# A change to a kernel

A Trainium2 kernel in Tile. Each change is traced through the code before it is run; then its result is given, and at the end why.

## The inputs

From the reference program:

~~~python
D_MODEL = 2048
BATCH = 1
SEQ = 512
DEPTH = 1
DEC_BATCH = 8
DEC_SEQ = 1
PAST_LEN = 4096
PAGE_SIZE = 128
HEAD_DIM = 64
ATTN_WIDTH = D_MODEL // 2
RWKV_WIDTH = D_MODEL - ATTN_WIDTH
N_Q_HEADS = ATTN_WIDTH // HEAD_DIM
N_KV_HEADS = N_Q_HEADS // 4
GQA_REP = N_Q_HEADS // N_KV_HEADS
KV_WIDTH = N_KV_HEADS * HEAD_DIM
N_RWKV_HEADS = RWKV_WIDTH // HEAD_DIM
WINDOW = 128
BLOCK = WINDOW
D_DECAY_LORA = max(32, int(round(1.8 * RWKV_WIDTH ** 0.5 / 32)) * 32)
D_ICLR_LORA = max(32, int(round(1.8 * RWKV_WIDTH ** 0.5 / 32)) * 32)
D_GATE_LORA = max(32, int(round(0.6 * RWKV_WIDTH ** 0.8 / 32)) * 32)
RWKV_PROJ = 3 * RWKV_WIDTH + D_DECAY_LORA + D_ICLR_LORA + D_GATE_LORA
QKV_COLS = ATTN_WIDTH + 2 * KV_WIDTH
IN_COLS = QKV_COLS + RWKV_PROJ
ATTN_SPLITS = (ATTN_WIDTH, ATTN_WIDTH + KV_WIDTH, QKV_COLS)
FFN_HIDDEN = ((8 * D_MODEL + 3 * 256 - 1) // (3 * 256)) * 256
RMS_EPS = 1e-5
GN_EPS = 64e-5
NEG_INF = -1e30
_drawn_inputs = setup_inputs
def setup_inputs(seed: int = 0) -> dict:
    key = jax.random.key(seed)
    ks = iter(jax.random.split(key, 40))
    f32 = jnp.float32
    nrm = lambda shape, s: jax.random.normal(next(ks), shape, f32) * s
    L = DEPTH
    n_buf = min(WINDOW, PAST_LEN)
    d = {}
    d["x_prompt"] = nrm((BATCH, SEQ, D_MODEL), 1.0)
    d["x_sample"] = nrm((DEC_BATCH, DEC_SEQ, D_MODEL), 1.0)
    d["cache_k"] = nrm((L, DEC_BATCH, n_buf, N_KV_HEADS, HEAD_DIM), 1.0)
    d["cache_v"] = nrm((L, DEC_BATCH, n_buf, N_KV_HEADS, HEAD_DIM), 1.0)
    d["state_wkv"] = nrm((L, DEC_BATCH, N_RWKV_HEADS, HEAD_DIM, HEAD_DIM), 0.5)
    d["state_shift"] = nrm((L, DEC_BATCH, RWKV_PROJ), 1.0)
    d["c_prompt"] = nrm((BATCH, D_MODEL), 1.0)
    d["c_sample"] = nrm((DEC_BATCH, D_MODEL), 1.0)
    d["w_ada"] = nrm((L, D_MODEL, 6 * D_MODEL), 0.5 * D_MODEL ** -0.5)
    d["b_ada"] = nrm((L, 6 * D_MODEL), 0.02)
    d["g_norm_mix"] = 1.0 + nrm((L, D_MODEL), 0.02)
    d["g_norm_ffn"] = 1.0 + nrm((L, D_MODEL), 0.02)
    d["w_in"] = nrm((L, D_MODEL, IN_COLS), D_MODEL ** -0.5)
    d["w_out"] = nrm((L, D_MODEL, D_MODEL), D_MODEL ** -0.5)
    d["attn_sinks"] = nrm((L, N_Q_HEADS), 1.0)
    d["mix_shift"] = jax.random.uniform(next(ks), (L, RWKV_PROJ), f32)
    d["decay_w0"] = jax.random.uniform(next(ks), (L, RWKV_WIDTH), f32, -5.0, 0.0)
    d["decay_up"] = nrm((L, D_DECAY_LORA, RWKV_WIDTH), 0.1)
    d["iclr_a0"] = nrm((L, RWKV_WIDTH), 0.1)
    d["iclr_up"] = nrm((L, D_ICLR_LORA, RWKV_WIDTH), 0.1)
    d["gate_up"] = nrm((L, D_GATE_LORA, RWKV_WIDTH), D_GATE_LORA ** -0.5)
    d["k_k"] = 0.85 + nrm((L, RWKV_WIDTH), 0.02)
    d["k_a"] = 1.0 + nrm((L, RWKV_WIDTH), 0.02)
    d["r_k"] = nrm((L, N_RWKV_HEADS, HEAD_DIM), 0.1)
    d["ln_x_w"] = 1.0 + nrm((L, RWKV_WIDTH), 0.02)
    d["ln_x_b"] = nrm((L, RWKV_WIDTH), 0.02)
    d["w_ffn_in"] = nrm((L, D_MODEL, 2 * FFN_HIDDEN), D_MODEL ** -0.5)
    d["w_ffn_out"] = nrm((L, FFN_HIDDEN, D_MODEL), FFN_HIDDEN ** -0.5)
    d["g_norm_final"] = 1.0 + nrm((D_MODEL,), 0.02)
    return d
def setup_inputs(seed=0):
    import zlib
    import numpy as np
    out = dict(_drawn_inputs(seed))
    spreads = {}
    factors = {'g_norm_ffn': 8.0,
     'attn_sinks': 13.001,
     'ln_x_w': 24.356,
     'ln_x_b': 24.229,
     'g_norm_final': 20.134,
     'r_k': 3.323}
    for name, (base, spread) in spreads.items():
        noise = np.random.default_rng([zlib.crc32(name.encode()), seed]).standard_normal(out[name].shape)
        drawn = base * np.exp(spread * noise) if base else spread * noise
        out[name] = jnp.asarray(drawn.astype(out[name].dtype))
    for name, factor in factors.items():
        out[name] = (out[name] * factor).astype(out[name].dtype)
    return out
~~~

## The kernel

This version passes the check below. Parts that the changes do not touch are left out, as marked.

~~~python
import math
from contextlib import ExitStack
import concourse.bass as bass
import concourse.tile as tile
from concourse import mybir
F32 = mybir.dt.float32
F32R = mybir.dt.float32r
AF = mybir.ActivationFunctionType
ALU = mybir.AluOpType
PSUM = bass.MemoryType.PSUM
DRAM = bass.MemoryType.DRAM
P = 128
KD = 16
T = 512
NS = 8
HB = 260
# ... lines 17 to 25 left out
class Paced:
    def __init__(self, kern, eng, per, base):
        self.kern, self.eng, self.per, self.base = kern, eng, per, base
    def __getattr__(self, name):
        f = getattr(self.eng, name)
        def call(out, *a, **kw):
# ... lines 32 to 48 stand in the diff
        self.sync = Paced(kern, nc.sync, 0, 0)
class Kern:
    def __init__(self, tc, I, O, upto="all"):
        self.tc, self.nc, self.I, self.O, self.upto = tc, tc.nc, I, O, upto
# ... lines 53 to 58 stand in the diff
        self.cat_out, self.cat_in = set(), 0
        self.psc = None
        self.squares = [None, None]
    def nm(self, s):
        self.n += 1
        return f"{s}_{self.n}"
    def unit(self, dram, place=None, pool=None, bufs=3):
        nc = self.nc
        n = dram.shape[-1]
        raw = self.w.tile([P, 512], F32, tag="raw", bufs=3, name=self.nm("raw"))
# ... lines 69 to 71 left out
        for eng in (nc.scalar, nc.vector):
# ... lines 73 to 75 left out
    def mm3(self, ps, m, wh, wl, aH, aL, k, first, last, halves=((0, 0), (1, 1))):
        nc = self.nc
        for i, (w, a) in enumerate(((wh, aH), (wh, aL), (wl, aH))):
            for h, bank in halves:
                nc.tensor.matmul(
                    ps[:m, bank, :HB], w, a[:, k, h, :],
                    start=first and i == 0, stop=last and i == 2, skip_group_check=True,
                )
    def main_tile(self, dram, aH, aL, ncol=128):
        ps = self.ps_m.tile([P, 2, 512], F32, tag="m", name=self.nm("pm"))
        for k in range(KD):
            if k % 4 == 0:
                wh, wl = self.unit(dram[:, k * ncol:(k + 4) * ncol])
            s = slice(k % 4 * ncol, (k % 4 + 1) * ncol)
            self.mm3(ps, ncol, wh[:, s], wl[:, s], aH, aL, k, k == 0, k == KD - 1)
            self.pump()
        return ps
    def spent(self, eng, us, more=0.0):
        t = max(self.free.get(eng, 0.0), self.done_at)
        self.free[eng] = t + us
        self.done_at = t + us + more
# ... lines 97 to 104 stand in the diff
            self.done_at = self.now()
            if next(job[0], "end") == "end":
                self.bg.remove(job)
            job[1] = self.done_at
    def start(self, gen):
        self.bg.append([gen, 0.0])
    def drain(self):
        while self.bg:
            self.pump()
    def split(self, H, L, src, ):
        nc = self.nc
        nc.scalar.copy(H, src)
        nc.vector.tensor_tensor(L, src, H.bitcast(F32), ALU.subtract)
    def aux(self, nm="pa"):
        return self.ps_a.tile([P, 512], F32, tag="a", bufs=2, name=self.nm(nm))
    def run(self):
        tc, nc, I = self.tc, self.nc, self.I
        R = dict(side="right")
        with ExitStack() as st:
            self.cp = st.enter_context(tc.tile_pool(name="const", bufs=1))
            self.w = st.enter_context(tc.tile_pool(name="wts", bufs=2))
            self.dr = st.enter_context(tc.tile_pool(name="dscr", bufs=1, space=DRAM))
# ... lines 127 to 131 left out
            self.TTd = [self.dr.tile([32, 32, 32], F32, name=f"TTd{i}") for i in range(8)]
# ... lines 133 to 135 left out
            with ExitStack() as st2:
# ... lines 137 to 139 left out
                hp = right.enter_context(tc.tile_pool(name="hp", bufs=1, **R))
                self.hH = hp.tile([P, KD, 2, HB], F32R, name="hH")
                self.hL = hp.tile([P, KD, 2, HB], F32R, name="hL")
                self.rc = left.enter_context(tc.tile_pool(name="rc", bufs=1))
                with tc.tile_pool(name="rp", bufs=1, **R) as self.rp:
# ... lines 145 to 147 left out
                    last = self.rwkv_phase()
                    while "ready" not in last:
                        self.filler()
                self.ap = right.enter_context(tc.tile_pool(name="sp", bufs=1, **R))
# ... lines 152 to 169 left out
                with tc.tile_pool(name="ap", bufs=1, **R) as self.ap:
# ... lines 171 to 175 left out
                self.fp = st.enter_context(tc.tile_pool(name="fpa", bufs=1, **R))
# ... lines 177 to 180 left out
                with tc.tile_pool(name="wk", bufs=1) as self.wk:
# ... lines 182 to 189 left out
    def load_consts(self):
        nc, I = self.nc, self.I
# ... lines 192 to 196 left out
        self.ident = cst[:, C_ID:C_ID + 128]
# ... lines 198 to 200 left out
        self.mr = cst[:, C_MR:C_MR + 32]
# ... lines 202 to 213 left out
        self.mod = self.cp.tile([P, 96, 9], F32, name="mod")
        self.G = self.cp.tile([P, 16, 9], F32, name="Gm")
        self.SC = self.cp.tile([P, 27, 2, 5], F32, name="SC")
        nc.gpsimd.memset(self.SC[:, I_G1], 0.0)
# ... lines 218 to 224 stand in the diff
        for f in range(n):
            nc.tensor.matmul(p2[:, f * 16:f * 16 + 9], res[:, f * 128:(f + 1) * 128], self.sel, start=True, stop=True)
        nc.vector.tensor_tensor(
            self.mod[:, f0:f0 + n, :],
            p2[:, :n * 16].rearrange("p (f t) -> p f t", f=n)[:, :, :9],
            self.par[:, P_BA + f0:P_BA + f0 + n].unsqueeze(2).broadcast_to([P, n, 9]),
            ALU.add,
        )
    def ada_mm(self, ps, raw, kg, c0, n):
        for j in range(4):
            self.nc.tensor.matmul(
                ps[32 * j:32 * j + 32, c0:c0 + n], self.cT[:, 4 * kg + j, :], raw[:, j * n:(j + 1) * n],
                start=kg == 0, stop=kg == 3, tile_position=(0, 32 * j), skip_group_check=True,
            )
    def ada_part(self, f):
# ... lines 240 to 248 stand in the diff
            self.done_at += 0.7
            yield
        yield from self.ada_finish(f, 2, ps)
    def h_part(self, k0, k1, xk, rstd):
# ... lines 253 to 258 left out
    def ada_gen(self):
        nc = self.px
        for c in (GT1, SH2, SC2, GT2):
            for q in range(4):
# ... lines 263 to 282 stand in the diff
                nc.tensor.transpose(p2[:, 0:128], res, self.ident)
                nc.vector.tensor_tensor(
                    self.mod[:, 4 * ci:4 * ci + 4, :], p2[:, 0:128].rearrange("p (f t) -> p f t", f=4)[:, :, 0:9],
                    self.par[:, P_BA + 4 * ci:P_BA + 4 * ci + 4].unsqueeze(2).broadcast_to([P, 4, 9]), ALU.add)
    def make_G(self, sc, g, f0=0, nf=16):
        nc = self.nc
        sl = slice(f0, f0 + nf)
# ... lines 290 to 303 left out
    def rstd_of(self, r, ps):
        nc = self.nc
        nc.scalar.activation(r, ps[:, :, :HB], AF.Sqrt, bias=self.eps_r, scale=1.0 / 2048)
        nc.vector.reciprocal(r, r)
# ... lines 308 to 318 stand in the diff
        t = self.rp.tile([P, 2, HB], F32, tag=tag, name=self.nm(tag))
        return t
    def startup(self):
        nc, I = self.nc, self.I
        xs = self.x_tiles()
        nc.sync.dma_start(self.cT[:, :, 0:9], I["c"])
# ... lines 325 to 331 left out
        ps = self.ps_m.tile([P, 2, 512], F32, tag="m", name="ssq1")
        for k in range(KD):
            sq = self.t520(("tC", "tD")[k % 2])
# ... lines 335 to 344 left out
        for _ in self.h_part(*stages[0], xk, rstd):
# ... lines 346 to 365 left out
        ps = self.ps_m.tile([P, 2, 512], F32, tag="m", name=self.nm("pm"))
# ... lines 367 to 371 left out
        ps = ps[:m]
# ... lines 373 to 379 left out
    def w_in_tile(self, idx):
# ... lines 381 to 384 left out
        ps = self.main_tile(src, self.hH, self.hL, m)
        while len(self.ring) >= 4 and self.ring[-4] not in self.used:
            self.pump()
        pc = self.new_pc(idx)
        nc.scalar.copy(pc[:m, 1:513].rearrange("p (h t) -> p h t", h=2), ps[:m, :, 0:256])
        nc.scalar.copy(self.SC[:m, idx], ps[:m, :, 255:260])
    def filler(self):
        if not self.spills:
            self.pump()
            return
# ... lines 395 to 401 stand in the diff
    def shift_mix(self, idx, d, rows=P, out=None):
        nc = self.px
        pc = self.pcs.pop(idx)
        cur = pc[:rows, 1:513]
        nc.gpsimd.tensor_tensor(d[:rows], pc[:rows, 0:512], cur, ALU.subtract)
        out = cur if out is None else out
        nc.vector.scalar_tensor_tensor(
            out, d[:rows], self.par[:rows, P_MIX + idx:P_MIX + idx + 1], cur, ALU.mult, ALU.add)
        return out
    def rwkv_phase(self):
        nc, rp, rc = self.nc, self.rp, self.rc
        self.scan = rp.tile([P, 128], F32, name="scan")
        nc.gpsimd.memset(self.scan, 1.0)
        nc.gpsimd.memset(self.scan[:, 0:128:32], 0.0)
        self.LW, self.LA = (rp.tile([P, 512], F32R, name=n) for n in ("LW", "LA"))
        self.SG0 = [rc.tile([P, 512], F32R, name=n) for n in ("SG0H", "SG0L")]
        self.TT = rc.tile([P, 1024], F32, tag="TT", name="TT").rearrange("p (q t) -> p q t", q=8)
        nc.gpsimd.memset(self.TT, 0.0)
# ... lines 420 to 435 stand in the diff
        hi, lo = slice(0, 64), slice(64, 128)
        for S, a, b in ((self.LW, hi, lo), (self.LA, lo, hi)):
            nc.scalar.copy(S[a], la[a])
            nc.vector.tensor_tensor(S[b], la[a], S[a].bitcast(F32), ALU.subtract)
        sg0, sg1 = self.shift_mix(I_G0, t512("tB")), self.shift_mix(I_G1, t512("tF"), 32)
        for t in (sg0, sg1):
            nc.scalar.activation(t, t, AF.Tanh, scale=0.5)
            nc.vector.tensor_scalar(t, t, 0.5, 0.5, ALU.mult, ALU.add)
# ... lines 444 to 450 stand in the diff
            for idx, job in ((8 + hp, self.seq(self.rwkv_prep1(d), self.rwkv_rest(d))), (hp, None),
                             (16 + hp, self.rwkv_prep2(d))):
                if idx not in self.pcs:
# ... lines 454 to 456 left out
        return pairs[-1]
# ... lines 458 to 462 left out
    def aux_c(self, half):
        if self.psc is None:
            self.psc = self.ps_a.tile([P, 2, 256], F32, bufs=1, name="psc")
        return self.psc[:, half]
# ... lines 467 to 471 left out
    def lora(self, hp, c0):
        t = self.rc.tile([P, 2, 256], F32R, tag="lf", bufs=1, name=self.nm("lf"))
        return self.unit(self.I["lora"][hp, :, c0:c0 + 256], (t[:, 0], t[:, 1]))
# ... lines 475 to 495 stand in the diff
        pa = self.aux("pa")
        for i in range(2):
            nc.tensor.matmul(pa, lw[i][:, 128:256], self.LA, start=i == 0, stop=i == 1)
        A = t512("tA")
        nc.scalar.activation(A, pw, AF.Tanh, bias=self.w0h[:, hp:hp + 1], scale=0.5)
        ta = t512("tD")
        nc.scalar.activation(ta, pa, AF.Tanh, bias=self.a0h[:, hp:hp + 1], scale=0.5)
# ... lines 503 to 509 left out
        nc.tensor.matmul(pn, self.bones, sq, start=True, stop=True)
# ... lines 511 to 514 left out
        Pi = t512("tC")
        nc.scalar.activation(Pi, B, AF.Exp, scale=-1.0)
        nc.scalar.activation(B, B, AF.Exp)
        nc.scalar.activation(A, A, AF.Exp)
        kf = t512("tH")
        nc.scalar.activation(kf, ta, AF.Identity, bias=self.kam[:, hp:hp + 1], scale=self.kah[:, hp:hp + 1])
        yield from self.recip(nrm)
        nc.vector.tensor_tensor(kf, kf, k, ALU.mult)
        nc.vector.tensor_scalar(ta, ta, 0.5, 0.5, ALU.mult, ALU.add)
        yield
        kk = nrm
        nc.vector.scalar_tensor_tensor(kk, k, col(P_KK), nrm, ALU.mult, ALU.mult)
        self.used.add(8 + hp)
# ... lines 528 to 546 stand in the diff
        pG = [self.aux("pG"), self.aux("pG")]
        for c in range(16):
# ... lines 549 to 610 stand in the diff
        nc.vector.tensor_tensor(BV, pb, v, ALU.mult)
        self.used.add(hp)
        d["ready"] = True
# ... lines 614 to 704 stand in the diff
        nc.scalar.activation(sq, yc, AF.Square)
        d["chain"] = True
        yield
        nc.vector.tensor_reduce(var, g3(sq), mybir.AxisListType.X, ALU.add)
        nc.scalar.activation(var, var, AF.Sqrt, bias=self.eps_g, scale=1.0 / 64)
        nc.vector.reciprocal(var, var)
        nc.vector.tensor_tensor(g3(yc), g3(yc), b3(var), ALU.mult)
        yield
        pt = self.aux("pt2")
        for q in range(4):
            nc.tensor.transpose(pt[:, q * 128:(q + 1) * 128], yc[:, q * 128:(q + 1) * 128], self.ident)
        yc = V
        nc.scalar.activation(yc, pt, AF.Identity, bias=col(P_LB), scale=col(P_LW))
        nc.gpsimd.tensor_tensor(yc, yc, BV, ALU.add)
# ... lines 719 to 726 stand in the diff
        nc.tensor.matmul(pg, wh[:, 128:256], self.SG1, start=False, stop=True)
        nc.vector.tensor_tensor(yc, yc, pg, ALU.mult)
        nc.sync.dma_start(self.catd[hp], yc)
        self.cat_out.add(hp)
        d["done"] = True
# ... lines 732 to 738 left out
    def attn_phase(self):
        nc, I, O, ap = self.nc, self.I, self.O, self.ap
# ... lines 741 to 758 left out
    def kv_gen(self):
        nc, O, ap = self.px, self.O, self.ap
        vf = []
        for gp in range(2):
            vf.append(ap.tile([P, T], F32, tag="q", bufs=4, name=self.nm("vf")))
# ... lines 764 to 778 left out
    def new_kv_sample(self):
        nc, I, O, ap = self.px, self.I, self.O, self.ap
# ... lines 781 to 791 left out
    def attn_pair(self, t, d):
        nc, I, ap = self.px, self.I, self.ap
# ... lines 794 to 801 left out
        m, nb, es, sums = sm[:, 0], sm[:, 1], sm[:, 2], sm[:, 3]
# ... lines 803 to 836 left out
        PT = ap.tile([P, 2, 4, 2, 128], F32, tag="PT", bufs=1, name=self.nm("PT"))
        for e in range(2):
            for b2 in range(2):
# ... lines 840 to 847 left out
                dst = PT[:, e, 2 * b2:2 * b2 + 2].rearrange("p b j q -> p (b j q)")
# ... lines 849 to 865 left out
    def attn_decode(self):
        nc, I, ap = self.px, self.I, self.ap
# ... lines 868 to 878 left out
        for hg in range(2):
            rows = slice(64 * hg, 64 * hg + 64)
# ... lines 881 to 893 left out
        for s4 in range(2):
# ... lines 895 to 902 left out
            for i in range(4):
                s = 4 * s4 + i
                for g in range(4):
                    gp, hg = g // 2, g % 2
                    rows = slice(64 * hg, 64 * hg + 64)
                    out = slice(32 * g, 32 * g + 32)
                    nc.tensor.matmul(psc[out, i * 128:i * 128 + 128], Q4[rows, gp, s, :],
                                     KT[gp][rows, i * 128:(i + 1) * 128], start=True, stop=True,
                                     skip_group_check=True, tile_position=(64 * hg, 32 * g))
# ... lines 912 to 946 left out
        for g in range(4):
            for b in range(2):
                ro = slice(64 * b, 64 * b + 64)
# ... lines 950 to 962 left out
    def rwkv_sample(self):
        nc, I, O, ap = self.px, self.I, self.O, self.ap
        b8 = lambda col: self.par[:, col:col + 8].unsqueeze(2).broadcast_to([P, 8, 8])
        X = ap.tile([P, 27, 8], F32, name="sX")
# ... lines 967 to 975 left out
        nc.scalar.activation(gd, gd, AF.Tanh, scale=0.5)
# ... lines 977 to 985 left out
        for i in range(4):
# ... lines 987 to 989 left out
            for j in range(2):
                hp = 2 * i + j
                kw = dict(skip_group_check=True)
# ... lines 993 to 1015 left out
        kk, kf = W6[:, 4], W6[:, 2]
# ... lines 1017 to 1048 left out
        for q in range(4):
            S_ = ap.tile([P, 1024], F32, tag="sS", bufs=1, name=self.nm("sS"))
            nc.sync.dma_start(S_, I["st"][:, q * 1024:(q + 1) * 1024])
            S = S_.rearrange("p (i j) -> p i j", j=64)
# ... lines 1053 to 1081 left out
        pY = self.aux("pYx")
        for h2 in range(2):
            rows = slice(64 * h2, 64 * h2 + 64)
# ... lines 1085 to 1101 left out
    def accumulate_half(self, o, n, ps, gt, h):
# ... lines 1103 to 1110 left out
        sq = self.fp.tile([P, 2, HB], F32, tag="sqh", bufs=2, name=self.nm("sqh"))[:, 0:n]
# ... lines 1112 to 1129 left out
    def norm_half(self, h, psum):
# ... lines 1131 to 1136 left out
        us = fp.tile([P, KD, 4], F32, tag="us", name=self.nm("us"))
# ... lines 1138 to 1191 left out
        nc, I = self.nc, self.I
# ... lines 1193 to 1204 left out
    def wout_half(self, h, kept):
        while self.cat_in < KD:
            self.pump()
        for o in range(0, KD, 2):
            mt = lambda: self.ps_m.tile([P, 2, 512], F32, tag="m", name=self.nm("po"))
            ps = mt()
            for j in range(2):
                if o + j not in kept:
                    pool = dict(pool=self.wk, bufs=6) if o in (2, 6, 10) else {}
                    u = self.unit(self.I["w_out"][o + j, :, 12 * 128:16 * 128], **pool)
                    if pool:
                        kept[o + j] = u
                wh, wl = kept.get(o + j, u)
# ... lines 1218 to 1224 stand in the diff
            if o < KD - 2:
                self.accumulate_half(o, 2, ps, GT1, h)
    def ffn_phase(self):
        tc, nc, I, O = self.tc, self.nc, self.I, self.O
        with ExitStack() as st:
# ... lines 1230 to 1232 left out
            def first_pair():
                ps = [mt("pm"), mt("pm")]
                us = [[], []]
                def half(i, h):
# ... lines 1237 to 1242 left out
                with tc.tile_pool(name="w2", bufs=1) as w2:
# ... lines 1244 to 1311 left out
            fp = st.enter_context(tc.tile_pool(name="fpb", bufs=1, side="right"))
            prev = None
            for b in range(FT // 4):
                g = []
                for j in range(4):
                    ht = 4 * b + j
                    if ht == 0:
                        pg, pu = first
# ... lines 1320 to 1323 left out
                    if ht:
                        pu = self.main_tile(I["w_fi"][2 * ht + 1], h2H, h2L)
# ... lines 1326 to 1333 left out
                prev = g
# ... lines 1335 to 1403 left out
OUTS = {
# ... lines 1405 to 1420 left out
def kernel(**inputs):
# ... lines 1422 to 1426 left out
    I = {k: nc.dram_tensor(f"in_{k}", v.shape, F32, kind="ExternalInput").ap() for k, v in arrays.items()}
    O = {k: nc.dram_tensor(f"out_{k}", s, F32, kind="ExternalOutput").ap() for k, s in OUTS.items()}
    with tile.TileContext(nc) as tc:
        Kern(tc, I, O).run()
    res = run_bass_kernel_spmd(nc, [{f"in_{k}": v for k, v in arrays.items()}], core_ids=[0])
    return unlayout(np, {k: res.results[0][f"out_{k}"] for k in OUTS})
~~~

## The check

Each version is built for the chip and then run in the instruction-level simulator with its race detector on. The run must end, and the outputs must be finite and agree with the reference within bounds. A version can fail by a data race, a semaphore race, a deadlock, NaN or inf, wrong values, a read of memory that it has not written, or a refusal by the build. The simulator fills memory that was never written with NaN and refuses most reads of bytes that still belong to an earlier tile. Tile gives a tile its slot at its first write; tiles of one tag take their slots in the order in which the code first writes them, while other ready work may be reordered; a deadlock over slots is found when the kernel is built. The race detector takes semaphore waits and drains, with what follows from them, as order. Queue order serves between TensorE's matmuls and transposes, except in the row-tile case below; on another engine it does not order a compute instruction's write after an earlier compute instruction's read, whatever the distance. It also counts as data races, when nothing orders them, two engines on one PSUM bank and 32-partition quadrant, reads included; two matmuls from different row tiles of one tiling mode into one bank and quadrant; and two Pool instructions in which different Q7 cores both read or both write the same 16 partitions, the cores being counted from each operand's start partition. A wait on an engine's compute instruction covers its earlier compute instructions. Most reads of SBUF or PSUM bytes last written under another tensor's name are refused, padding included.

## Change 1, to the kernel above

~~~diff
--- before.py
+++ after.py
@@ -32,17 +32,19 @@
             if name == "dma_start":
                 self.kern.spent(self.eng, 1.0, 1.5)
             else:
-                per = self.per
-                if name == "matmul" and a[0].dtype == F32R:
-                    per /= 4
-                self.kern.spent(self.eng, self.base + per * math.prod(out.shape[1:]), 0.1)
+                us = self.base + self.per * math.prod(out.shape[1:])
+                if name == "transpose":
+                    us = 0.12
+                elif name == "matmul":
+                    us = 0.04 if kw.get("tile_position") else us / 4 if a[0].dtype == F32R else us
+                self.kern.spent(self.eng, us, 0.1)
             return f(out, *a, **kw)
         return call
 class PacedCore:
     def __init__(self, kern):
         nc = kern.nc
         self.nc = nc
-        self.tensor = Paced(kern, nc.tensor, 0.0017, 0.06)
+        self.tensor = Paced(kern, nc.tensor, 0.002, 0.03)
         self.vector = Paced(kern, nc.vector, 0.0011, 0.08)
         self.scalar = Paced(kern, nc.scalar, 0.001, 0.2)
         self.gpsimd = Paced(kern, nc.gpsimd, 0.0023, 0.1)
@@ -53,6 +55,7 @@
         self.n = 0
         self.bg = []
         self.free, self.done_at = {}, 0.0
+        self.calls, self.every = 0, 1
         self.px = PacedCore(self)
         self.nada = 0
         self.sample_done = self.kv_done = self.decode_done = False
@@ -97,8 +100,11 @@
     def now(self, us=0.0):
         self.free[self.nc.tensor] = self.free.get(self.nc.tensor, 0.0) + us
         return self.free[self.nc.tensor]
-    def pump(self, us=0.62):
+    def pump(self, us=0.73):
         self.now(us)
+        self.calls += 1
+        if self.calls % self.every:
+            return
         for job in list(self.bg):
             if job[1] > self.now():
                 continue
@@ -218,7 +224,7 @@
         self.cT = self.cp.tile([P, KD, 32], F32, name="cT")
     def ada_finish(self, f0, n, ps):
         nc = self.px
-        res = self.w.tile([P, 512], F32, tag="ar", bufs=3, name=self.nm("adar"))
+        res = self.w.tile([P, 512], F32, tag="ar", bufs=2, name=self.nm("adar"))
         nc.scalar.copy(res[:, :n * 128], ps[:, :n * 128])
         yield
         p2 = self.aux("adT")
@@ -240,9 +246,10 @@
         nc = self.nc
         ps = self.aux_c(f // 2 % 2)
         for kg in range(4):
-            tag, n = (("RR", 2), ("L3", 3), ("As", 1), ("L3", 3), ("RR", 2), ("L3", 3))[self.nada % 6]
+            pool, tag, n = ((self.rc, "XA", 2), (self.rc, "TT", 1), (self.rc, "XA", 2), (self.rc, "As", 1),
+                            (self.rp, "KB", 1))[self.nada % 5]
             self.nada += 1
-            raw = self.rc.tile([P, 1024], F32, tag=tag, bufs=n, name=self.nm("araw"))
+            raw = pool.tile([P, 1024], F32, tag=tag, bufs=n, name=self.nm("araw"))
             nc.sync.dma_start(raw, self.I["w_ada1"][f // 2, kg])
             self.ada_mm(ps, raw, kg, 0, 256)
             self.spent(nc.tensor, 0.45)
@@ -263,20 +270,18 @@
                 ci = c // 4 + q
                 ps = self.hold("ada")
                 for k in range(0, KD, 2):
-                    raws = []
-                    for i in range(2):
-                        raws.append(self.w.tile([P, 512], F32, tag="ar", bufs=3, name=self.nm("ar")))
-                        nc.sync.dma_start(raws[i], self.I["w_ada2"][ci - 8, k + i])
+                    raw = self.rc.tile([P, 2, 512], F32, tag="XA", bufs=2, name=self.nm("ar"))
+                    self.nc.sync.dma_start(raw, self.I["w_ada2"][ci - 8, k:k + 2].rearrange("k p n -> p k n"))
                     for i in range(2):
                         for j in range(4):
                             self.nc.tensor.matmul(
-                                ps[32 * j:32 * j + 32, 0:128], self.cT[:, k + i, :], raws[i][:, j * 128:(j + 1) * 128],
+                                ps[32 * j:32 * j + 32, 0:128], self.cT[:, k + i, :], raw[:, i, j * 128:(j + 1) * 128],
                                 start=k + i == 0, stop=k + i == KD - 1, tile_position=(0, 32 * j), skip_group_check=True,
                             )
-                    self.spent(self.nc.tensor, 0.6)
-                    for _ in range(4):
-                        yield
-                res = self.w.tile([P, 512], F32, tag="ar", bufs=3, name=self.nm("adar"))[:, 0:128]
+                    self.spent(self.nc.tensor, 0.5)
+                    self.done_at += 2
+                    yield
+                res = self.w.tile([P, 512], F32, tag="ar", bufs=2, name=self.nm("adar"))[:, 0:128]
                 nc.scalar.copy(res, ps[:, 0:128])
                 yield
                 p2 = self.aux("adT")
@@ -308,11 +313,9 @@
         return r
     def x_tiles(self):
         tiles = []
-        for pool, tag, bufs, size, n in (
-                (self.rc, "LS", 2, 2048, 3), (self.rc, "LS", 2, 2048, 3), (self.rc, "Z", 2, 2048, 3),
-                (self.rc, "Z", 2, 2048, 3), (self.rc, "TT", 1, 1024, 1), (self.rp, "KB", 1, 1024, 1),
-                (self.rc, "V", 2, 520, 1), (self.rc, "V", 2, 520, 1)):
-            t = pool.tile([P, size], F32, tag=tag, bufs=bufs, name=self.nm("x"))
+        for tag, size, n in (("M", 1040, 2), ("M", 1040, 2), ("S", 1040, 2), ("S", 1040, 2)) + tuple(
+                (tag, size, 1) for tag, size in (("L3", 768), ("BW", 768), ("KR", 768), ("vT", 520)) for _ in range(2)):
+            t = self.rc.tile([P, size], F32, tag=tag, bufs=2, name=self.nm("x"))
             tiles.append((t[:, 0:n * 2 * HB].rearrange("p (k h t) -> p k h t", k=n, h=2), n))
         return tiles
     def t520(self, tag):
@@ -395,7 +398,7 @@
         idx, dram, scols = self.spills.pop(0)
         nc = self.nc
         ps = self.main_tile(self.I["w_in"][idx], self.hH, self.hL)
-        t = self.w.tile([P, 512], F32, tag="ar", bufs=3, name=self.nm("sp"))
+        t = self.w.tile([P, 512], F32, tag="ar", bufs=2, name=self.nm("sp"))
         nc.scalar.copy(t.rearrange("p (h t) -> p h t", h=2), ps[:, :, 0:256])
         nc.vector.tensor_copy(scols, ps[:, :, 256:260])
         nc.sync.dma_start(dram, t)
@@ -420,16 +423,8 @@
         self.As = rc.tile([P, 1024], F32, tag="As", name="As")
         self.Tt = rc.tile([P, 256], F32, name="Tt")
         self.SG1 = rc.tile([P, 512], F32R, name="SG1")
-        self.Z = [rc.tile([P, 2048], F32, tag="Z", bufs=2, name=f"Z{j}").rearrange("p (c e i) -> p c e i", c=16, e=2)
-                  for j in range(2)]
-        for z in self.Z:
-            nc.gpsimd.memset(z, 0.0)
-        self.LSs = []
-        for j in range(2):
-            ls = rc.tile([P, 2048], F32, tag="LS", bufs=2, name=f"LS{j}").rearrange("p (a c j) -> p a c j", a=2, c=16)
-            nc.gpsimd.tensor_copy(ls[0:64].rearrange("p a c j -> p (a c) j"),
-                                  self.ident[0:64, 0:64].unsqueeze(1).broadcast_to([64, 32, 64]))
-            self.LSs.append(ls)
+        self.id2 = rc.tile([P, 64], F32, name="id2")
+        nc.vector.tensor_tensor(self.id2, self.ident[:, 0:64], self.ident[:, 64:128], ALU.add)
         t512 = lambda tag: rp.tile([P, 520], F32, tag=tag, name=self.nm(tag))[:, 0:512]
         la = self.shift_mix(I_WA, t512("tA"))
         nc.scalar.activation(la[0:64], la[0:64], AF.Tanh)
@@ -444,7 +439,8 @@
         self.split(*self.SG0, sg0)
         self.split(self.SG1[0:32], self.SG1[32:64], sg1)
         nc.scalar.copy(self.SG1[64:128], self.SG1[0:64].bitcast(F32))
-        pairs = [{"ready": True, "done": True, "chain": True, "prep1": True, "solved": True}] * 3
+        self.every = 2
+        pairs = [{"ready": True, "done": True, "chain": True, "prep1": True, "solved": True, "merged": True}] * 3
         for hp in range(8):
             d = {"hp": hp, "prev": pairs[-1], "prev2": pairs[-2], "prev3": pairs[-3]}
             pairs.append(d)
@@ -475,21 +471,23 @@
     def rwkv_prep1(self, d):
         nc, I, rp, rc = self.px, self.I, self.rp, self.rc
         hp = d["hp"]
-        while not {"ready", "prep1"} <= d["prev"].keys() or "done" not in d["prev3"]:
+        while not {"ready", "prep1"} <= d["prev"].keys() or "merged" not in d["prev2"] or "done" not in d["prev3"]:
             yield
         col = lambda b: self.par[:, b + hp:b + hp + 1]
         c3 = lambda a: a.rearrange("p (c t) -> p c t", t=32)
         def t512(tag):
             t = rp.tile([P, 520], F32, tag=tag, name=self.nm(tag))
             return t[:, 0:512]
-        d["L3"] = L3 = rc.tile([P, 2, 4, 128], F32, tag="L3", bufs=3, name=self.nm("L3"))
+        L3 = rc.tile([P, 768], F32, tag="L3", bufs=2, name=self.nm("L3"))
+        d["aT"] = aT = L3[:, 0:512]
+        d["AK"] = AK = L3[:, 512:768].rearrange("p (e q s) -> p e q s", e=2, q=4)
         d["PC"] = PC = rc.tile([P, 16], F32, tag="PC", bufs=3, name=self.nm("PC"))
         lw = self.lora(hp, 0)
         sq = t512("tF")
         k = self.shift_mix(8 + hp, sq)
         nc.scalar.activation(sq, k, AF.Square, scale=col(P_KK))
-        for _ in range(3):
-            yield
+        self.done_at += 2.2
+        yield
         pw = self.aux("pw")
         for i in range(2):
             nc.tensor.matmul(pw, lw[i][:, 0:128], self.LW, start=i == 0, stop=i == 1)
@@ -528,19 +526,18 @@
         at = A
         nc.vector.scalar_tensor_tensor(at, kk, -1.0, A, ALU.mult, ALU.mult)
         yield
-        KB = rp.tile([P, 1024], F32, tag="KB", name=self.nm("KB")).rearrange("p (c a t) -> p c a t", c=16, a=2)
-        nc.gpsimd.tensor_tensor(KB[:, :, 0], c3(kf), c3(Pi), ALU.mult)
+        KB = rp.tile([P, 1024], F32, tag="KB", name=self.nm("KB")).rearrange("p (a c t) -> p a c t", a=2, c=16)
+        nc.gpsimd.tensor_tensor(KB[:, 0], c3(kf), c3(Pi), ALU.mult)
         nc.vector.tensor_tensor(kk, kk, ta, ALU.mult)
-        nc.vector.tensor_tensor(KB[:, :, 1], c3(kk), c3(Pi), ALU.mult)
+        nc.vector.tensor_tensor(KB[:, 1], c3(kk), c3(Pi), ALU.mult)
         nc.vector.tensor_copy(PC, c3(B)[:, :, 31])
         d.update(kf=kf, B=B, KB=KB, t512=t512)
         yield
-        KBc = lambda ri, c: KB[ri, c].rearrange("p a t -> p (a t)")
         AB = rc.tile([P, 8, 32], F32, tag="AB", name=self.nm("AB"))
         pT = self.aux("pT")
         for q in range(4):
             nc.tensor.transpose(pT[:, q * 128:(q + 1) * 128], at[:, q * 128:(q + 1) * 128], self.ident)
-        nc.scalar.copy(L3[:, :, :, 0:64], pT.rearrange("p (q e n) -> p e q n", q=4, e=2))
+        nc.scalar.copy(aT, pT)
         yield
         while "solved" not in d["prev"]:
             yield
@@ -549,62 +546,60 @@
             ro = slice(32 * (c % 4), 32 * (c % 4) + 32)
             for e in range(2):
                 ri = slice(64 * e, 64 * e + 64)
-                nc.tensor.matmul(pG[e][ro, c // 4 * 64:c // 4 * 64 + 64], at[ri, c * 32:(c + 1) * 32], KBc(ri, c),
+                nc.tensor.matmul(pG[e][ro, c // 4 * 64:c // 4 * 64 + 64], at[ri, c * 32:(c + 1) * 32], KB[ri, :, c],
                                  start=True, stop=True, skip_group_check=True, tile_position=(64 * e, 32 * (c % 4)))
         mab = self.ma.unsqueeze(1).broadcast_to([P, 4, 32])
         for e in range(2):
             g4 = pG[e][:, 0:256].rearrange("p (q n) -> p q n", q=4)
             nc.vector.tensor_tensor(AB[:, 4 * e:4 * e + 4], g4[:, :, 32:64], mab, ALU.mult)
-            nc.vector.tensor_tensor(L3[:, e, :, 64:96], g4[:, :, 0:32], mab, ALU.mult)
-        nc.gpsimd.memset(L3[:, :, :, 96:128], 0.0)
+            nc.vector.tensor_tensor(AK[:, e], g4[:, :, 0:32], mab, ALU.mult)
         yield
         q2 = (self.nc.gpsimd, self.nc.sync)
         q2[0].dma_start(self.ABd[hp].rearrange("(q c) t s -> (c t) q s", c=4), AB)
         for g in range(4):
             q2[g % 2].dma_start(self.As[32 * g:32 * g + 32].rearrange("p (t s) -> p t s", s=32), self.ABd[hp])
         d["prep1"] = True
+        self.done_at += 7
         yield
     def rwkv_prep2(self, d):
         nc, I, rp, rc = self.px, self.I, self.rp, self.rc
         while "kf" not in d or "done" not in d["prev2"]:
             yield
         hp, kf, B, KB, t512 = (d[n] for n in ("hp", "kf", "B", "KB", "t512"))
-        rt = t512("tC")
+        d["rt"] = rt = rc.tile([P, 520], F32, tag="RR", bufs=2, name=self.nm("RR"))[:, 0:512]
         r = self.shift_mix(hp, rt)
         col = lambda b: self.par[:, b + hp:b + hp + 1]
-        c3 = lambda a: a.rearrange("p (c t) -> p c t", t=32)
-        KBc = lambda ri, c: KB[ri, c].rearrange("p a t -> p (a t)")
-        d["RR"] = RR = rc.tile([P, 2, 512], F32, tag="RR", bufs=2, name=self.nm("RR"))
-        d["LS"] = LS = self.LSs[hp % 2]
+        b8 = lambda a: a.rearrange("p (g n) -> p g n", g=8)
+        d["BW"] = BW = rc.tile([P, 768], F32, tag="BW", bufs=2, name=self.nm("BW"))
+        d["KR"] = KR = rc.tile([P, 768], F32, tag="KR", bufs=2, name=self.nm("KR"))
         d["BV"] = BV = rc.tile([P, 520], F32, tag="BV", bufs=2, name=self.nm("BV"))[:, 0:512]
         nc.vector.tensor_tensor(rt, r, B, ALU.mult)
-        nc.gpsimd.tensor_copy(RR[0:64, 0], rt[0:64])
-        nc.scalar.dma_start(RR[0:64, 1], rt[64:128])
         d["v"] = v = rc.tile([P, 520], F32, tag="V", bufs=2, name=self.nm("V"))[:, 0:512]
         self.shift_mix(16 + hp, v, out=v)
         self.used.add(16 + hp)
         bon = r
         nc.vector.scalar_tensor_tensor(bon, r, col(P_RK), kf, ALU.mult, ALU.mult)
         yield
-        mrb = self.mr[64:128].unsqueeze(1).broadcast_to([64, 16, 32])
-        pA = [self.aux("pA"), self.aux("pA")]
-        for c in range(16):
-            for e in range(2):
-                ri = slice(64 * e, 64 * e + 64)
-                nc.tensor.matmul(pA[e][64:128, c * 32:(c + 1) * 32], KBc(ri, c), rt[ri, c * 32:(c + 1) * 32],
-                                 start=True, stop=True, skip_group_check=True, tile_position=(64 * e, 64))
-        for e in range(2):
-            nc.vector.tensor_tensor(c3(RR[64:128, e]), c3(pA[e][64:128]), mrb, ALU.mult)
-        yield
-        KBf = KB.rearrange("p c a t -> p (c a t)")
-        for half in range(2):
+        mrb = self.mr.unsqueeze(1).broadcast_to([P, 8, 32])
+        pR = self.aux("pR")
+        for a in range(2):
+            for c in range(16):
+                ro = slice(32 * (c % 4), 32 * (c % 4) + 32)
+                for e in range(2):
+                    ri = slice(64 * e, 64 * e + 64)
+                    o = a * 256 + (4 * e + c // 4) * 32
+                    nc.tensor.matmul(pR[ro, o:o + 32], KB[ri, a, c], rt[ri, c * 32:(c + 1) * 32],
+                                     start=True, stop=True, skip_group_check=True, tile_position=(64 * e, 32 * (c % 4)))
+        for a, dst in enumerate((KR, BW)):
+            nc.vector.tensor_tensor(b8(dst)[:, :, 64:96], b8(pR[:, 256 * a:256 * a + 256]), mrb, ALU.mult)
+        yield
+        for a, dst in enumerate((KR, BW)):
             pT = self.aux("pT")
-            for i in range(4):
-                c2 = (4 * half + i) * 128
-                nc.tensor.transpose(pT[:, i * 128:(i + 1) * 128], KBf[:, c2:c2 + 128], self.ident)
-            for odd in range(2):
-                nc.scalar.copy(LS[64:128, :, 8 * half + odd:8 * half + 8:2].rearrange("p e c j -> p c e j"),
-                               pT[64 * odd:64 * odd + 64].rearrange("p (c e j) -> p c e j", c=4, e=2))
+            KBf = KB[:, a].rearrange("p c t -> p (c t)")
+            for q in range(4):
+                nc.tensor.transpose(pT[:, q * 128:(q + 1) * 128], KBf[:, q * 128:(q + 1) * 128], self.ident)
+            nc.scalar.copy(b8(dst)[:, :, 0:64].rearrange("p (e q) j -> p e q j", e=2),
+                           pT.rearrange("p (q e j) -> p e q j", q=4, e=2))
             yield
         pb = self.aux("pb")
         nc.tensor.matmul(pb, self.bones, bon, start=True, stop=True)
@@ -614,91 +609,111 @@
         yield
     def rwkv_rest(self, d):
         nc, I, rc = self.px, self.I, self.rc
-        hp, L3, PC = (d[n] for n in ("hp", "L3", "PC"))
+        hp, aT, AK, PC = (d[n] for n in ("hp", "aT", "AK", "PC"))
         As = self.As.rearrange("p (t s) -> p t s", s=32)
         Tt = self.Tt.rearrange("p (j t) -> p j t", j=8)
         eng = nc.vector
         nc.gpsimd.memset(self.Tt, 0.0)
         for g in range(4):
             nc.gpsimd.memset(self.Tt[32 * g:32 * g + 32, g:256:36], 1.0)
-        for s in range(31):
-            n = 31 - s
-            m = s // 4 + 1
+        for u in range(31, 0, -1):
+            m0 = u // 4
+            m = 8 - m0
             tmp = rc.tile([P, 128], F32, tag="stmp", bufs=1, name=self.nm("stmp"))
-            tv = tmp[:, :m * n].rearrange("p (j t) -> p j t", j=m)
+            tv = tmp[:, :m * u].rearrange("p (j s) -> p j s", j=m)
             eng.tensor_tensor(
-                tv, Tt[:, 0:m, s:s + 1].broadcast_to([P, m, n]),
-                As[:, s + 1:32, s].unsqueeze(1).broadcast_to([P, m, n]), ALU.mult)
-            eng.tensor_tensor(Tt[:, 0:m, s + 1:32], Tt[:, 0:m, s + 1:32], tv, ALU.add)
-            yield
+                tv, Tt[:, m0:8, u:u + 1].broadcast_to([P, m, u]),
+                As[:, u, 0:u].unsqueeze(1).broadcast_to([P, m, u]), ALU.mult)
+            eng.tensor_tensor(Tt[:, m0:8, 0:u], Tt[:, m0:8, 0:u], tv, ALU.add)
+            if u % 2:
+                yield
         TT = self.TT
-        Td = rc.tile([P, 8, 32], F32, tag="AB", name=self.nm("Td"))
         q2 = (self.nc.gpsimd, self.nc.sync)
         for g in range(4):
             q2[g % 2].dma_start(self.TTd[hp][:, g:32:4], Tt[32 * g:32 * g + 32])
-        q2[0].dma_start(Td, self.TTd[hp].rearrange("(q c) s t -> (c s) q t", c=4))
+        for c4 in range(4):
+            q2[0].dma_start(TT[32 * c4:32 * c4 + 32, :, 32 * c4:32 * c4 + 32],
+                            self.TTd[hp].rearrange("(q c) t s -> c t q s", c=4)[c4])
         d["solved"] = True
-        yield
-        for c4 in range(4):
-            ro = slice(32 * c4, 32 * c4 + 32)
-            nc.vector.tensor_copy(TT[ro, :, 32 * c4:32 * c4 + 32], Td[ro])
-        yield
+        self.done_at += 9
+        yield
+        while "ready" not in d:
+            yield
+        V, rt, BW, KR, BV = (d[n] for n in ("v", "rt", "BW", "KR", "BV"))
+        g4 = lambda a: a.rearrange("p (e q n) -> p e q n", e=2, q=4)
+        W, KR4 = g4(BW), g4(KR)
         for e in range(2):
             pu = self.aux("pu")
-            for cq in range(4):
-                nc.tensor.matmul(pu[:, cq * 128:(cq + 1) * 128], L3[:, e, cq, :], TT[:, 4 * e + cq, :],
+            for q in range(4):
+                nc.tensor.matmul(pu[:, q * 96:q * 96 + 96], TT[:, 4 * e + q, :], W[:, e, q, :],
                                  start=True, stop=True, skip_group_check=True)
-            nc.scalar.copy(L3[:, e], pu.rearrange("p (q n) -> p q n", q=4))
-            yield
-        while "ready" not in d:
-            yield
-        V, RR, LS, BV = (d[n] for n in ("v", "RR", "LS", "BV"))
-        while "chain" not in d["prev2"]:
-            yield
-        Z = self.Z[hp % 2]
-        SF = L3[0:64, 1, 0, :].rearrange("p (e i) -> p e i", e=2)
-        nc.gpsimd.memset(Z[0:64, 0], 0.0)
+            nc.scalar.copy(BW[:, 384 * e:384 * e + 384], pu[:, 0:384])
+        yield
+        M = rc.tile([P, 1040], F32, tag="M", bufs=2, name=self.nm("M"))[:, 0:1024]
+        S = rc.tile([P, 1040], F32, tag="S", bufs=2, name=self.nm("S"))[:, 0:1024].rearrange("p (c i) -> p c i", c=16)
+        vT = rc.tile([P, 520], F32, tag="vT", bufs=2, name=self.nm("vT"))[:, 0:512]
         pV = self.aux("pV")
-        for cq in range(4):
-            nc.tensor.transpose(pV[:, cq * 128:(cq + 1) * 128], V[:, cq * 128:(cq + 1) * 128], self.ident)
-        for c4 in range(4):
-            nc.scalar.copy(Z[64:96].rearrange("p (q c) e i -> p c q (e i)", c=4)[:, c4],
-                           pV[32 * c4:32 * c4 + 32].rearrange("p (q n) -> p q n", q=4))
-        yield
+        for q in range(4):
+            nc.tensor.transpose(pV[:, q * 128:(q + 1) * 128], V[:, q * 128:(q + 1) * 128], self.ident)
+        nc.scalar.copy(vT, pV)
+        M3 = M.rearrange("p (c j) -> p c j", c=16)
+        rt3 = rt.rearrange("p (c t) -> p c t", c=16)
+        aT4 = aT.rearrange("p (q e n) -> p q e n", q=4, e=2)
+        vT4 = vT.rearrange("p (q e n) -> p q e n", q=4, e=2)
+        id2 = self.id2.unsqueeze(1).broadcast_to([P, 4, 64])
+        rows = lambda c: slice(32 * (c % 4), 32 * (c % 4) + 32)
+        for e in range(2):
+            pK = self.aux("pK")
+            for c in range(16):
+                nc.tensor.matmul(pK[rows(c), c // 4 * 96:c // 4 * 96 + 96], AK[rows(c), e, c // 4], W[rows(c), e, c // 4],
+                                 start=True, stop=True, skip_group_check=True, tile_position=(32 * (c % 4), 32 * (c % 4)))
+            nc.vector.tensor_tensor(KR[:, 384 * e:384 * e + 384], KR[:, 384 * e:384 * e + 384], pK[:, 0:384], ALU.add)
+        yield
+        for q in range(4):
+            pM = self.aux("pM")
+            for c in range(4 * q, 4 * q + 4):
+                for e in range(2):
+                    nc.tensor.matmul(pM[64 * e:64 * e + 64, c % 4 * 96:c % 4 * 96 + 96], aT4[rows(c), q, e], W[rows(c), e, q],
+                                     start=True, stop=True, skip_group_check=True, tile_position=(32 * (c % 4), 64 * e))
+            pM3 = pM[:, 0:384].rearrange("p (c n) -> p c n", c=4)
+            cs = slice(4 * q, 4 * q + 4)
+            nc.vector.tensor_tensor(M3[:, cs], pM3[:, :, 0:64], id2, ALU.add)
+            nc.vector.tensor_tensor(rt3[:, cs], rt3[:, cs], pM3[:, :, 64:96], ALU.add)
+            if q % 2:
+                yield
+        d["merged"] = True
+        ph = self.aux_c(hp % 2)
         for c in range(16):
-            ps = self.aux_c(hp % 2)
-            for e, o in ((0, 96), (1, 64)):
-                nc.tensor.matmul(ps[o:o + 32, 0:64], L3[:, e, c // 4, (c % 4) * 32:(c % 4) * 32 + 32], Z[:, c, e],
-                                 start=True, stop=True, skip_group_check=True, tile_position=(0, o))
-            nc.vector.tensor_copy(Z[96:128, c, 0], ps[96:128, 0:64])
-            nc.scalar.copy(Z[96:128, c, 1], ps[64:96, 0:64])
+            ps = ph[:, c % 4 * 64:c % 4 * 64 + 64]
+            for e in range(2):
+                nc.tensor.matmul(ps[64 * e:64 * e + 64], KR4[rows(c), e, c // 4, 0:64], vT4[rows(c), c // 4, e],
+                                 start=True, stop=c == 0, skip_group_check=True, tile_position=(32 * (c % 4), 64 * e))
+            if c:
+                for e in range(2):
+                    ri = slice(64 * e, 64 * e + 64)
+                    nc.tensor.matmul(ps[ri], M3[ri, c], S[ri, c - 1],
+                                     start=False, stop=True, skip_group_check=True, tile_position=(64 * e, 64 * e))
+            nc.scalar.activation(S[:, c], ps, AF.Copy, scale=PC[:, c:c + 1])
             self.done_at += 0.2
             yield
-            dst = Z[0:64, c + 1] if c < 15 else SF
-            for e in range(2):
-                ro = slice(64 * e, 64 * e + 64)
-                nc.tensor.matmul(ps[ro, 64:128], LS[:, e, c, :], Z[:, c, e], start=True, stop=True, skip_group_check=True,
-                                 tile_position=(0, 64 * e))
-            for e in range(2):
-                ro = slice(64 * e, 64 * e + 64)
-                if e:
-                    nc.scalar.activation(dst[:, e], ps[ro, 64:128], AF.Copy, scale=PC[ro, c:c + 1])
-                else:
-                    nc.vector.tensor_scalar(dst[:, e], ps[ro, 64:128], PC[ro, c:c + 1], None, ALU.mult)
-            self.done_at += 0.2
-            yield
-        nc.gpsimd.dma_start(self.O["wkvp"][:, hp], SF)
+        for e in range(2):
+            nc.gpsimd.dma_start(self.O["wkvp"][:, hp, e], S[64 * e:64 * e + 64, 15])
         pY = self.aux("pY")
         for c in range(16):
             for e in range(2):
                 o = (c // 4 * 2 + e) * 64
-                nc.tensor.matmul(pY[32 * (c % 4):32 * (c % 4) + 32, o:o + 64], RR[:, e, c * 32:c * 32 + 32], Z[:, c, e],
-                                 start=True, stop=True, skip_group_check=True, tile_position=(0, 32 * (c % 4)))
+                nc.tensor.matmul(pY[rows(c), o:o + 64], KR4[rows(c), e, c // 4, 64:96], vT4[rows(c), c // 4, e],
+                                 start=True, stop=c == 0, skip_group_check=True, tile_position=(32 * (c % 4), 32 * (c % 4)))
+                if c:
+                    ri = slice(64 * e, 64 * e + 64)
+                    nc.tensor.matmul(pY[rows(c), o:o + 64], rt[ri, c * 32:c * 32 + 32], S[ri, c - 1],
+                                     start=False, stop=True, skip_group_check=True, tile_position=(64 * e, 32 * (c % 4)))
         col = lambda b: self.par[:, b + hp:b + hp + 1]
         g3 = lambda a: a.rearrange("p (g i) -> p g i", i=64)
         b3 = lambda a: a.unsqueeze(2).broadcast_to([P, 8, 64])
-        yc, sq = RR[:, 0], RR[:, 1]
-        mu, var = L3[:, 0, 0, 0:8], L3[:, 0, 0, 8:16]
+        yc, sq = M[:, 0:512], M[:, 512:1024]
+        mv = rc.tile([P, 16], F32, tag="mv", bufs=2, name=self.nm("mv"))
+        mu, var = mv[:, 0:8], mv[:, 8:16]
         nc.vector.tensor_reduce(mu, g3(pY), mybir.AxisListType.X, ALU.add)
         nc.vector.tensor_scalar(mu, mu, 1.0 / 64, None, ALU.mult)
         nc.vector.tensor_tensor(g3(yc), g3(pY), b3(mu), ALU.subtract)
@@ -719,8 +734,8 @@
         wh, wl = self.lora(hp, 384)
         nc.scalar.copy(wh[64:128, 128:256], wl[64:128, 128:256].bitcast(F32))
         yield
-        for _ in range(3):
-            yield
+        self.done_at += 2.2
+        yield
         pg = self.aux("pg")
         for i, (w, g) in enumerate(((wh, self.SG0[0]), (wh, self.SG0[1]), (wl, self.SG0[0]))):
             nc.tensor.matmul(pg, w[:, 0:128], g, start=i == 0, stop=False)
@@ -1218,7 +1233,7 @@
                 for kk in range(4):
                     s = slice(kk * 128, (kk + 1) * 128)
                     self.mm3(ps, P, wh[:, s], wl[:, s], *self.cat[1], kk, kk == 0, kk == 3, ((h, j),))
-                    self.pump(0.4)
+                    self.pump(0.37)
                 if o == KD - 2:
                     self.accumulate_half(o + j, 1, ps[:, j:j + 1], GT1, h)
                     ps = mt()
~~~

### Trace

1. Hunks in diff order.
- H1: `Paced` cost estimates for transpose and matmul; host-side numbers.
- H2, H3: `calls`, `every`; `pump` advances jobs only on every `every`-th call.
- H4, H8: tag "ar" `bufs` 3 to 2 in `ada_finish` and `filler`.
- H5: `ada_part` raws rotate over rc "XA"(2), "TT", "XA", "As" and rp "KB".
- H6: `ada_gen` loads one `[P,2,512]` "XA" tile; `res` on "ar"(2).
- H7: `x_tiles` move to tags M, S (1040), L3, BW, KR (768), vT (520), all `bufs=2`.
- H9: Z and LS removed; `id2` added.
- H10: `every = 2`; key "merged".
- H11: prep1 waits on "merged"; L3 becomes `aT` (512) plus `AK` (256).
- H12: KB layout `(a c t)`; `aT` copy; `pG` moving operand `KB[ri, :, c]`; one memset removed.
- H13: prep2 gets `rt`, BW, KR; one bank `pR` replaces `pA[0]`, `pA[1]`; transposes into `[..., 0:64]`.
- H14: `rwkv_rest` gets a reversed solve, DMA into TT, and new matmul groups `pu`, `pK`, `pM`, `ph`, `pY`; M, S, vT, mv.
- H15, H16: pacing only.

2. H1 to H3, H10, H15, H16 change emission order only. `drain` loops while `self.bg` is non-empty and `pump` acts on every second call, so jobs still advance. `self.now(us)` runs before the early return, so the clock keeps rising and `job[1] > self.now()` eventually releases a job.

3. H7, count of x blocks. Old: 3+3+3+3+1+1+1+1 = 16. New: four tiles with n=2 and eight with n=1, 8+8 = 16 = KD. Slices: n=2 needs 2·2·260 = 1040 of 1040; n=1 needs 520 of 768 or 520. Each tag holds two tiles on two slots, so startup does not over-subscribe them.

4. H4 to H6, H8. Tag "ar" is `bufs=2` at all three printed sites. `ada_part` raws are `[P,1024]`, and "XA" in `ada_gen` is 2·512 = 1024 words, the same size. The x tiles no longer use "TT" or "KB", so the raws are their first users. Each raw is written by its DMA and read only by `ada_mm`, then released. The `ada_gen` matmuls use `tile_position=(0, 32*j)`: one row position, four column tiles, no change from before. The rc total loses Z and LS (32 KiB) and gains about M, S 16.3 KiB, BW, KR 12 KiB, vT 4.1 KiB, XA 8 KiB, while L3 and RR shrink by about 10 KiB; the full total cannot be formed because pool lines are left out.

5. H9. `id2 = ident[:, 0:64] + ident[:, 64:128]`: both inputs start at partition 0, all 128×64 words written before `M3` reads them.

6. H11, H12. `aT` is fully written by `nc.scalar.copy(aT, pT)`; `AK[:, e]` is written for e = 0, 1 on all partitions, shape `[P,4,32]`. The removed memset covered `L3[..., 96:128]`, which no longer exists. `pG[e]` keeps one bank per e: row position 64e always maps to bank e, so row tiles stay apart. `KB[ri, :, c]` is `[64, 2, 32]`, steps 512 and 1 within the row, 64 columns as before.

7. H13, the new `pR` group. Question: do two row tiles write one bank and quadrant? `pR = self.aux("pR")` is one `[P,512]` fp32 tile, 2 KiB per partition, one bank. The matmul is `nc.tensor.matmul(pR[ro, o:o + 32], KB[ri, a, c], rt[ri, ...], tile_position=(64 * e, 32 * (c % 4)))`, K = 64, M = 32.
- a=0, c=0, e=0: rows 0:64, output partitions 0:32, o = 0.
- a=0, c=0, e=1: rows 64:128, output partitions 0:32, o = 128.
- a=0, c=9: partitions 32:64, o = 64 for e=0 and 192 for e=1.
- a=1, c=15: partitions 96:128, o = 352 and 480.

In each pair `ro` does not depend on e, so both instructions write the same quadrant of the same bank, from row positions 0 and 64, in one tiling mode (64×32), back to back. The columns differ.

8. Is that pair ordered? The Trainium skill, "PSUM — Partial Sum Buffer", states that different row tiles cannot access one bank at the same time and that software must synchronize them, and that a different address in the same bank and quadrant still collides. The check accepts TensorE queue order except across row tiles. Between the e=0 and e=1 instructions the code has no wait, no drain and no instruction of another engine; Tile gives two TensorE instructions queue order only. The operands of both (KB, `rt`) are ready before the first, so a wait on them precedes the pair and does not separate it. The removed block had `pA = [self.aux("pA"), self.aux("pA")]`, a separate bank per e, and that separation went with it. This is a data race, met at hp=0, a=0, c=0 on every schedule.

9. Does anything fail before `pR`? Its inputs: `rt` is written by `shift_mix` as `d` and then by `tensor_tensor(rt, r, B)`, all 512 columns; KB halves are written in prep1 before "kf" is set. Output free size 32, stationary `[64,32]`, start partitions equal to the tile position. No illegal operand appears.

10. Remaining H13. `b8(dst)` is `[P,8,96]`; columns 64:96 come from `pR`, columns 0:64 from the transposes, so BW and KR are fully written before "ready". `mrb` now reads `self.mr` on all 128 partitions; the constant's layout is left out.

11. H14, solve and TT. u=31: m0=7, m=1, 31 words; u=16: m0=4, m=4, 64 words; u=1: m=8, 8 words; the largest, u=19, gives 4·19 = 76, within 128. The DMA into diagonal blocks of TT relies on the printed `memset(self.TT, 0.0)` for the rest. `pu` uses full-array matmuls, 4·96 = 384 columns.

12. H14, further tiled groups.
- `pK`: position (32j, 32j); each row tile has its own quadrant, so no clash.
- `pM`: q=0, c=0..3, row positions 0, 32, 64, 96, output partitions 64e:64e+64 of one bank, mode 32×64. c=0 and c=1 at e=0 both write quadrants 0 and 1 from different row tiles with only queue order. A second race.
- `pY`: the accumulate matmuls at rows 64e for e=0, 1 share quadrant c%4 of one bank in mode 64×32. A third race.
- `ph`: the start matmul for c+1 (row 32(c+1)%128) has no data dependence on `S[:, c]`, and shares a bank with the ScalarE read; Tile's bank tracking orders that cross-engine pair.

13. Slots and generator waits. prep1(hp) needs "merged" of hp−2, the point after the last reads of `aT` and `AK` in `pM`, which matches L3 at `bufs=2`; `mu`, `var` moved to `mv`. prep2(hp) waits for "done" of hp−2, covering RR, BW, KR at two slots. The wait on "chain" of prev2 was removed with Z; M, S, vT of hp are allocated after "ready", which implies prep2 ran and hence "done" of hp−2. The seed dictionaries carry "merged". Sharing of tag "a" across yields depends on `hold` and other lines that are left out, so a build deadlock is not shown.

14. Weighing. A refusal for space or a slot cycle would come first but is not shown by the printed lines. The `pR` pair of step 8 is certain on every schedule and comes before `pM` and `pY`, since `rwkv_rest` waits for "ready". The forecast is a data race reported on the PSUM bank of `pR`, between matmuls from row positions 0 and 64.

Verdict before the run: it fails with a data race (chance of passing: 4 in 100).

### Result

The version failed with a data race.

~~~text
PsumBankConflict: PSUM bank conflict (core 0): PE WRITE(pR_336_2211) and the earlier PE WRITE(pR_336_2211) both use PSUM bank 5, partitions 0-31, and nothing orders them: the earlier instruction is PE instruction #1224 and engine PE is only synchronized with PE instructions through #1211. PSUM collision: two Tensor Engine matmuls from different row tiles (stationary operands at SBUF partitions 0 and 64, tiling mode 64x32) write the same PSUM bank quadrant (partitions 0-31 and 0-31) without ordering. The PE array runs different row tiles of one tiling mode concurrently; on trn2 this is NRT error 1004 (PSUM_COLLISION) at 4 or more fp32 columns per matmul and silently wrong sums at 1-2 columns.
Prior Instruction I-2212 :  PE Matmult wait:S[DVE_49]>=236 out=[dt.float32@pR_336_2211_set:[[512, 32], [1, 32]]] in=[dt.float32@RR_323_2161_set:[[520, 64], [1, 32]], dt.float32@KB_322_2156_set:[[1024, 64], [1, 32]]] start_tensor_calc=True stop_tensor_calc=True tile_size=(64, 32) tile_position=(0, 0) 
Current Instruction I-2213 :  PE Matmult out=[dt.float32@pR_336_2211_set+128:[[512, 32], [1, 32]]] in=[dt.float32@RR_323_2161_set+33280:[[520, 64], [1, 32]], dt.float32@KB_322_2156_set+65536:[[1024, 64], [1, 32]]] start_tensor_calc=True stop_tensor_calc=True tile_size=(64, 32) tile_position=(64, 0) 
~~~

## Trying a fix

Steps 7 and 8 found it: `pR_336` in bank 5, I-2212 at (0, 0) and I-2213 at (64, 0), mode 64x32, columns 0 and 128 of partitions 0-31. Step 12's `pM` and `pY` pairs are mended too: one row tile per PSUM tile.

~~~diff
--- before.py
+++ after.py
@@ -581,16 +581,17 @@
         nc.vector.scalar_tensor_tensor(bon, r, col(P_RK), kf, ALU.mult, ALU.mult)
         yield
-        mrb = self.mr.unsqueeze(1).broadcast_to([P, 8, 32])
-        pR = self.aux("pR")
-        for a in range(2):
-            for c in range(16):
-                ro = slice(32 * (c % 4), 32 * (c % 4) + 32)
-                for e in range(2):
-                    ri = slice(64 * e, 64 * e + 64)
-                    o = a * 256 + (4 * e + c // 4) * 32
+        mrb = self.mr.unsqueeze(1).broadcast_to([P, 4, 32])
+        for e in range(2):
+            pR = self.aux("pR")
+            ri = slice(64 * e, 64 * e + 64)
+            for a in range(2):
+                for c in range(16):
+                    ro = slice(32 * (c % 4), 32 * (c % 4) + 32)
+                    o = a * 128 + c // 4 * 32
                     nc.tensor.matmul(pR[ro, o:o + 32], KB[ri, a, c], rt[ri, c * 32:(c + 1) * 32],
                                      start=True, stop=True, skip_group_check=True, tile_position=(64 * e, 32 * (c % 4)))
-        for a, dst in enumerate((KR, BW)):
-            nc.vector.tensor_tensor(b8(dst)[:, :, 64:96], b8(pR[:, 256 * a:256 * a + 256]), mrb, ALU.mult)
+            for a, dst in enumerate((KR, BW)):
+                nc.vector.tensor_tensor(b8(dst)[:, 4 * e:4 * e + 4, 64:96],
+                                        pR[:, 128 * a:128 * a + 128].rearrange("p (g n) -> p g n", g=4), mrb, ALU.mult)
         yield
         for a, dst in enumerate((KR, BW)):
@@ -670,15 +671,15 @@
             nc.vector.tensor_tensor(KR[:, 384 * e:384 * e + 384], KR[:, 384 * e:384 * e + 384], pK[:, 0:384], ALU.add)
         yield
-        for q in range(4):
+        for r in range(4):
             pM = self.aux("pM")
-            for c in range(4 * q, 4 * q + 4):
+            for q in range(4):
                 for e in range(2):
-                    nc.tensor.matmul(pM[64 * e:64 * e + 64, c % 4 * 96:c % 4 * 96 + 96], aT4[rows(c), q, e], W[rows(c), e, q],
-                                     start=True, stop=True, skip_group_check=True, tile_position=(32 * (c % 4), 64 * e))
+                    nc.tensor.matmul(pM[64 * e:64 * e + 64, q * 96:q * 96 + 96], aT4[rows(r), q, e], W[rows(r), e, q],
+                                     start=True, stop=True, skip_group_check=True, tile_position=(32 * r, 64 * e))
             pM3 = pM[:, 0:384].rearrange("p (c n) -> p c n", c=4)
-            cs = slice(4 * q, 4 * q + 4)
+            cs = slice(r, 16, 4)
             nc.vector.tensor_tensor(M3[:, cs], pM3[:, :, 0:64], id2, ALU.add)
             nc.vector.tensor_tensor(rt3[:, cs], rt3[:, cs], pM3[:, :, 64:96], ALU.add)
-            if q % 2:
+            if r % 2:
                 yield
         d["merged"] = True
@@ -699,8 +700,14 @@
         for e in range(2):
             nc.gpsimd.dma_start(self.O["wkvp"][:, hp, e], S[64 * e:64 * e + 64, 15])
-        pY = self.aux("pY")
-        for c in range(16):
-            for e in range(2):
-                o = (c // 4 * 2 + e) * 64
+        col = lambda b: self.par[:, b + hp:b + hp + 1]
+        g3 = lambda a: a.rearrange("p (g i) -> p g i", i=64)
+        b3 = lambda a: a.unsqueeze(2).broadcast_to([P, 8, 64])
+        yc, sq = M[:, 0:512], M[:, 512:1024]
+        mv = rc.tile([P, 16], F32, tag="mv", bufs=2, name=self.nm("mv"))
+        mu, var = mv[:, 0:8], mv[:, 8:16]
+        for e in range(2):
+            pY = self.aux("pY")
+            for c in range(16):
+                o = c // 4 * 64
                 nc.tensor.matmul(pY[rows(c), o:o + 64], KR4[rows(c), e, c // 4, 64:96], vT4[rows(c), c // 4, e],
                                  start=True, stop=c == 0, skip_group_check=True, tile_position=(32 * (c % 4), 32 * (c % 4)))
@@ -709,13 +716,8 @@
                     nc.tensor.matmul(pY[rows(c), o:o + 64], rt[ri, c * 32:c * 32 + 32], S[ri, c - 1],
                                      start=False, stop=True, skip_group_check=True, tile_position=(64 * e, 32 * (c % 4)))
-        col = lambda b: self.par[:, b + hp:b + hp + 1]
-        g3 = lambda a: a.rearrange("p (g i) -> p g i", i=64)
-        b3 = lambda a: a.unsqueeze(2).broadcast_to([P, 8, 64])
-        yc, sq = M[:, 0:512], M[:, 512:1024]
-        mv = rc.tile([P, 16], F32, tag="mv", bufs=2, name=self.nm("mv"))
-        mu, var = mv[:, 0:8], mv[:, 8:16]
-        nc.vector.tensor_reduce(mu, g3(pY), mybir.AxisListType.X, ALU.add)
-        nc.vector.tensor_scalar(mu, mu, 1.0 / 64, None, ALU.mult)
-        nc.vector.tensor_tensor(g3(yc), g3(pY), b3(mu), ALU.subtract)
+            y3, me = g3(pY[:, 0:256]), mv[:, e:8:2]
+            nc.vector.tensor_reduce(me, y3, mybir.AxisListType.X, ALU.add)
+            nc.vector.tensor_scalar(me, me, 1.0 / 64, None, ALU.mult)
+            nc.vector.tensor_tensor(g3(yc)[:, e:8:2], y3, me.unsqueeze(2).broadcast_to([P, 4, 64]), ALU.subtract)
         nc.scalar.activation(sq, yc, AF.Square)
         d["chain"] = True
~~~

Each `pR` now holds row tile 64e only, each `pM` one r, and each `pY` one e for the 64x32 matmuls; a reused slot waits for the Vector reads. Columns reach 256, 384 and 256. No loop needs two live tiles, so slot demand should not rise. The strided `cs` and `e:8:2` restore the old order. The risk left is a hidden fault: values, space, or the mask `self.mr` on partitions 0 to 63, whose layout is left out. Chance of passing: 66 in 100.

The patched version passed the check.

The pass shows that the `pR` collision is gone and that the two-slot "a" tiles still build; the patched version was not run on a chip. It cures the fault: in each `pR`, `pM` and `pY` tile, one 32-partition quadrant is written by one row tile per tiling mode. The words "one row tile per PSUM tile" are too broad for `pY`: its 32x32 matmuls still come from four row tiles, each in its own quadrant. The patch gives up the alternation of row tiles of one mode within a quadrant. No run tested the `pM` and `pY` hunks alone. The worry about `self.mr` rested on a left-out line; the check passes with it.

## Why change 1 failed

The deciding rule is in the message, and the Trainium skill, "PSUM — Partial Sum Buffer", agrees: different row tiles may not write one bank and quadrant at once, even at disjoint columns. Before the change, `pA = [self.aux("pA"), self.aux("pA")]` gave each `e` its own bank. At 32 columns per matmul, the skill page gives error 1004 on a chip as well.

The trace in hindsight. Steps 7 and 8 decided it and hold.

Step 13 is false in "the last reads of `aT` and `AK` in `pM`": `AK` is read in the `pK` matmuls, and `pM` reads `aT4` and `W`. Both precede "merged", so the conclusion holds. Step 1 lists the `pG` operand and the removed memset under H12; both stand in the next hunk, H13, which does not affect the verdict.

Steps 4, 10 and 13 rested on left-out lines. The failing run reached the simulator, which settles space and a slot deadlock at build for that version, and the pass settles them for the patched version. The patched version also reads `self.mr` on all partitions.

The patched version regroups `pM` and `pY`, which fits step 12, but those two races were never run as failures and stay unproven. In the failing version's `pY`, a matmul of another mode stands between the two accumulates. The `ph` group is unchanged and passes, as step 12 expected.

To carry over. When a change merges PSUM tiles or adds matmuls with `tile_position`, list for each bank and 32-partition quadrant which row positions write it. Two row positions of one tiling mode there need separate banks or quadrants, or a wait or drain between them; disjoint columns do not help.
